# A change to a kernel

A Trainium2 kernel in raw Bass. Each change is traced through the code before it is run; then its result is given, and at the end why.

## The inputs

From the reference program:

~~~python
D_MODEL = 1024
BATCH = 1
SEQ = 512
DEPTH = 1
DEC_BATCH = 8
DEC_SEQ = 8
PAST_LEN = 2048
PAGE_SIZE = 128
D_INNER = 2 * D_MODEL
SSD_HEAD_DIM = 64
SSD_HEADS = D_INNER // SSD_HEAD_DIM
SSD_GROUPS = 8
SSD_STATE = 128
SSD_CONV = 4
SSD_CHUNK = 128
CONV_DIM = D_INNER + 2 * SSD_GROUPS * SSD_STATE
ATT_HEADS = 16
ATT_HEAD_DIM = 64
KV_HEADS = 4
GQA_REP = ATT_HEADS // KV_HEADS
ATT_WIDTH = ATT_HEADS * ATT_HEAD_DIM
KV_WIDTH = KV_HEADS * ATT_HEAD_DIM
MOBA_BLOCK = 256
MOBA_TOPK = 3
Q_BLOCK = 128
ROT_DIM = ATT_HEAD_DIM // 4
ROPE_THETA = 500000.0
MEM_TOKENS = 256
MEM_HEADS = 4
MEM_HEAD_DIM = 256
MEM_WIDTH = MEM_HEADS * MEM_HEAD_DIM
D_FF = 2816
FFN_CONV = 3
N_BRANCH = 3
RMS_EPS = 1e-6
NEG_INF = -1e30
IN_SPLITS = (D_INNER, CONV_DIM, SSD_HEADS, ATT_WIDTH, KV_WIDTH, KV_WIDTH, MEM_WIDTH, N_BRANCH * D_MODEL)
D_IN_PROJ = D_INNER + CONV_DIM + SSD_HEADS + ATT_WIDTH + 2 * KV_WIDTH + MEM_WIDTH + N_BRANCH * D_MODEL
~~~

The reference program's inputs, by name, type and shape:

~~~text
x_prompt: float32 [1, 512, 1024]
x_sample: float32 [8, 8, 1024]
cache_k: float32 [1, 160, 128, 4, 64]
cache_v: float32 [1, 160, 128, 4, 64]
cache_mem_k: float32 [1, 8, 256, 4, 256]
cache_mem_v: float32 [1, 8, 256, 4, 256]
state_ssm: float32 [1, 8, 32, 64, 128]
state_conv: float32 [1, 8, 3, 4096]
state_ffn_conv: float32 [1, 8, 2, 5632]
page_table: int32 [8, 16]
mem_prompt: float32 [1, 256, 1024]
norm1_w: float32 [1, 1024]
w_in: float32 [1, 1024, 11808]
ssd_conv_w: float32 [1, 4, 4096]
ssd_conv_b: float32 [1, 4096]
dt_bias: float32 [1, 32]
a_log: float32 [1, 32]
d_skip: float32 [1, 32]
ssd_norm_w: float32 [1, 2048]
mem_norm_w: float32 [1, 1024]
w_mem_kv: float32 [1, 1024, 2048]
w_ssd_out: float32 [1, 2048, 1024]
w_attn_out: float32 [1, 1024, 1024]
w_mem_out: float32 [1, 1024, 1024]
w_o: float32 [1, 1024, 1024]
norm2_w: float32 [1, 1024]
w_up: float32 [1, 1024, 5632]
ffn_conv_w: float32 [1, 3, 5632]
ffn_conv_b: float32 [1, 5632]
w_down: float32 [1, 2816, 1024]
final_norm_w: float32 [1024]
~~~

## The kernel

This version passes the check below. Parts that the changes do not touch are left out, as marked.

~~~python
from collections import namedtuple
from contextlib import ExitStack
import numpy as np
import concourse.bass as bass
from concourse import mybir
F32 = mybir.dt.float32
F32R = mybir.dt.float32r
ALU = mybir.AluOpType
ACT = mybir.ActivationFunctionType
AX = mybir.AxisListType.X
P = 128
D = 1024
KT = D // P
SEQ = 512
NB, DT = 8, 8
TS = NB * DT
# ... lines 17 to 19 left out
HEADS = 32
GROUPS = 8
GH = HEADS // GROUPS
# ... lines 23 to 44 left out
CST, CST_W = offsets([
    ("ident", P), ("ones", P), ("upto_p", P), ("after_p", P), ("upto_s", TS), ("after_s", TS),
# ... lines 47 to 58 left out
    for G in range(GROUPS):
# ... lines 60 to 84 left out
def build_program(nc, io):
    ctx = ExitStack()
    with ctx:
        def sb(name, shape, dt=F32):
            return ctx.enter_context(nc.sbuf_tensor(name, shape, dt))
        def stage_sb(stack, name, shape, dt=F32):
            return stack.enter_context(nc.sbuf_tensor(name, shape, dt))
        def sem(name):
            return ctx.enter_context(nc.semaphore(name))
# ... lines 94 to 112 left out
        ident, ones = c_("ident"), c_("ones")
        dps = ctx.enter_context(nc.psum_tensor("dps", [P, 2, 2, 512], F32))
        psA = ctx.enter_context(nc.psum_tensor("psA", [P, 512], F32))
        psLE = ctx.enter_context(nc.psum_tensor("psLE", [P, 2, 512], F32))
        psL, psE = psLE[:, 0, :], psLE[:, 1, :]
# ... lines 118 to 166 left out
        def norm_stage(name, src, wname, hi, lo, width=T, ready={}, plain=None, summed=None, meanwhile=None):
# ... lines 168 to 177 left out
            if width == T:
                sp = lambda ap: two(ap)
                ps = psLE[:, :, 0:HALF]
                spans = [(0, 0, HALF), (1, HALF, HALF)]
            else:
                sp = lambda ap: ap
                ps = psLE[:, 0, 0:width]
                spans = [(0, 0, width)]
            def pe_f(pe):
                pe.wait_ge(sq_used, done + kts)
                for b, c0, cw in spans:
                    mm = pe.matmul(psLE[:, b, 0:cw], ones, acc[:, c0:c0 + cw], start=True, stop=True)
# ... lines 190 to 192 left out
                    for s, v in ready.get(k, ()):
                        act.wait_ge(s, v)
                    if k >= 2:
                        act.wait_ge(sq_used, done + k - 1)
                    act.activation(sq[:, k % 2, :], src[:, k, :], ACT.Square).then_inc(sq_ready, 1)
                act.wait_ge(mean_ready, norms + 1)
                act.activation(rs[:], rs[:], ACT.Sqrt).then_inc(root_ready, 1)
                if hi is not None:
                    for k in range(kts):
                        act.wait_ge(t_ready, done + k + 1)
                        act.activation(hi[:, k, 0:width], t[:, k % 2, :], ACT.Copy).then_inc(hi_ready, 1)
            def dve_f(dve):
                link = chains["dve"]
                for waits in ready.values():
                    for s, v in waits:
                        dve.wait_ge(s, v)
                for k in range(kts if summed is None else 0):
                    dve.wait_ge(sq_ready, done + k + 1)
                    if k == 0:
                        dve.tensor_copy(acc[:], sq[:, 0, :]).then_inc(sq_used, 1)
                    else:
                        dve.tensor_tensor(acc[:], acc[:], sq[:, k % 2, :], ALU.add).then_inc(sq_used, 1)
                    dve.wait_ge(sq_used, done + k + 1)
                dve.wait_ge(sum_full, norms + 1)
                dve.tensor_scalar(sp(rs[:]), ps, 1.0 / D, EPS, ALU.mult, ALU.add).then_inc(mean_ready, 1)
                if meanwhile:
                    meanwhile(dve)
                dve.wait_ge(root_ready, norms + 1)
                link(dve.reciprocal(rs[:], rs[:]))
                if hi is None:
                    for k in range(kts):
                        dve.scalar_tensor_tensor(plain[:, k, :], src[:, k, :], f_(wname, k), rs[:],
                                                 ALU.mult, ALU.mult).then_inc(t_ready, 1)
                    return
                for k in range(kts + 1):
                    if k < kts:
                        dve.scalar_tensor_tensor(t[:, k % 2, :], src[:, k, :], f_(wname, k), rs[:],
                                                 ALU.mult, ALU.mult).then_inc(t_ready, 1)
                    if k:
                        dve.wait_ge(hi_ready, done + k)
                        dve.tensor_tensor(lo[:, k - 1, 0:width], t[:, (k - 1) % 2, :], hi[:, k - 1, 0:width].bitcast(F32),
                                          ALU.subtract).then_inc(norm_lo, 1)
                        dve.wait_ge(norm_lo, done + k)
            return Stage(pe_f, act_f, dve_f)
        s0 = ExitStack()
        x_t = stage_sb(s0, "x_t", [P, KT, T])
        def act_load(act):
            for j in range(2):
                half = slice(j * KT // 2, (j + 1) * KT // 2)
                act.dma_start(x_t[:, half, :], io["x_t"][:, half, :]).then_inc(x_in[j], 16)
            act.dma_start(cst[:], io["cst"][:, 0:CST_A]).then_inc(cst_in, 16)
            act.dma_start(fea[:], io["fea"]).then_inc(fea_in, 16)
        def dve_scale(dve):
            link = chains["dve"]
            dve.wait_ge(fea_in, 16)
            for name, w in (("convw", NCV * SCONV), ("convb", NCV), ("ssdn", 16),
                            ("fconvw", FT * FCONV), ("fconvb", FT)):
                a, _ = FEA[name]
                link(dve.tensor_scalar(fea[:, a:a + w], fea[:, a:a + w], 0.5, None, ALU.mult))
        norm1 = norm_stage("norm1", x_t, "norm1", xn_hi, xn_lo, ready={0: ((x_in[0], 16),), KT // 2: ((x_in[1], 16),)},
                           meanwhile=dve_scale)
        s0.close()
        ssd_stack = ExitStack()
        ss = lambda n, s, d=F32: stage_sb(ssd_stack, n, s, d)
        cbuf = ss("cbuf", [P, 2, CW])
        cout = ss("cout", [P, 2, CW])
        cth = ss("cth", [P, CW])
        feat = ss("feat", [P, 2, 6, T])
        xg2, bg2, cg2, zg2 = feat[:, :, 0:2, :], feat[:, :, 2, :], feat[:, :, 3, :], feat[:, :, 4:6, :]
        yg = ss("yg", [P, 2, T])
        btok = ss("btok", [P, P])
        xdt, xdtd, xds = ss("xdt", [P, 256]), ss("xdtd", [P, 256]), ss("xds", [TS, 256])
        l_exp, e_exp = ss("l_exp", [P, 512]), ss("e_exp", [P, 512])
        state = ss("state", [P, 2, 256])
        st_in = ss("st_in", [P, NB, 256])
        bm = ss("bm", [TS, NB, P])
# ... lines 269 to 274 stand in the diff
        acol = ss("acol", [HEADS, 1])
        ssd_stack.close()
        era.close()
        tap_ready, conv_ready = sem("tap_ready"), sem("conv_ready")
        th_ready, feat_ready = sem("th_ready"), sem("feat_ready")
        zth_ready = sem("zth_ready")
        a_full, le_full, rb_ready, exp_ready, tok_ready = (sem(k) for k in ("a_full", "le_full", "rb_ready", "exp_ready", "tok_ready"))
        bm_ready = sem("bm_ready")
        m_ready, y_full, y_free = sem("m_ready"), sem("y_full"), sem("y_free")
        yo_full, ysb_ready = sem("yo_full"), sem("ysb_ready")
        n_full, n_free = sem("n_full"), sem("n_free")
        st_landed, ssm_out = sem("st_landed"), sem("ssm_out")
        gate_ready, gsq_ready, gsum_full, gvar_ready, groot_ready, grs_ready, grs_full = (
            sem(f"g_{k}") for k in ("gate", "sq", "sum", "var", "root", "rs", "rs_full"))
        gt_ready, ghi_ready, glo_ready = sem("gt_ready"), sem("ghi_ready"), sem("glo_ready")
        cs_hi, cs_done = sem("cs_hi"), sem("cs_done")
        def cols(ap2, off, w=1):
            return ap2[:, bass.ds(off, w)]
        def flat(t3):
            return t3[:].rearrange("p k t -> p (k t)")
        def by_seq(ap):
            return ap.rearrange("p (b t) -> p b t", b=NB)
        def per_head(ap):
            return ap.rearrange("p (h d) -> p h d", h=GH)
        def spread(ap, m, w):
            return ap.rearrange("p (h o) -> p h o", o=1).to_broadcast([m, GH, w])
        def over_heads(ap, m, w):
            return ap.rearrange("p (o i) -> p o i", o=1).to_broadcast([m, GH, w])
        STEPS = (0, CH, 1, 2, 3)
        def step_of(s):
            c = STEPS[s]
            m = P if c < CH else TS
            return c, m, slice(c * P, c * P + m)
        def group_heads(G):
            return slice(G * GH, G * GH + GH)
        def tail_at(N, u):
            return N * 2 + u if u < 2 else N + (16 if u == 2 else 24)
        def xg_of(G):
            return xg2[:, G % 2]
        def zg_of(G):
            return zg2[:, G % 2]
        e_seq = e_exp[:, 0:GH * TS].rearrange("p (b h t) -> p h b t", b=NB, h=GH)
        def pe_chunk(pe, G, s):
            c, m, at = step_of(s)
            n = G * 5 + s
            xg, bg, cg = xg_of(G), bg2[:, G % 2], cg2[:, G % 2]
            if s == 0:
# ... lines 322 to 330 stand in the diff
            for j in range(2):
# ... lines 332 to 341 stand in the diff
                      start=False, stop=True).then_inc(le_full, 1)
        def pe_products(pe, G, s, carried):
            c, m, at = step_of(s)
            lv, ev = per_head(l_exp[0:m, 0:GH * m]), per_head(e_exp[:, 0:GH * m])
            for h in range(GH):
                o = psY[(h % 2) * 64:(h % 2) * 64 + 64, (h // 2) * m:(h // 2 + 1) * m]
                pe.matmul(o, xdt[0:m, h * 64:h * 64 + 64], lv[:, h, :], start=True, stop=not carried)
                if carried:
                    pe.matmul(o, state[:, G % 2, h * 64:h * 64 + 64], ev[:, h, :], start=False, stop=True)
        def pe_chunk_out(pe, G, s):
            c, m, at = step_of(s)
            n = G * 5 + s
            if c < CH:
                pe.wait_ge(m_ready, n + 1)
            if n:
                pe.wait_ge(y_free, n)
            if G and s == 0:
                pe.wait_ge(gvar_ready, G)
                pe.wait_ge(gt_ready, 2 * G)
            pe_products(pe, G, s, 0 < c < CH)
            if c < CH:
                pe.matmul(psY[:, 256:512], btok[:], xdtd[:], start=True, stop=True).then_inc(y_full, 1)
                return
            pe.wait_ge(ysb_ready, G + 1)
            for half in range(2):
                for j in range(2):
                    out = psY[:, P + j * P:P + (j + 1) * P].rearrange("p (h f r t) -> p f r h t", h=2, f=2, r=4)[:, half]
                    own = ident.rearrange("p (r h t) -> p r h t", r=4, h=GH)[:, :, 2 * j:2 * j + 2, :]
                    mm = pe.matmul(out, ysb[:, half * 256 + j * P:half * 256 + (j + 1) * P], own, start=True, stop=True)
            mm.then_inc(y_full, 1)
        def pe_past(pe, G):
            n = G * 5 + STEPS.index(CH)
            pe.wait_ge(m_ready, n + 1)
            pe.wait_ge(st_landed, G * 16 + 16)
            for half in range(2):
                for r in range(4):
                    b = half * 4 + r
                    mm = pe.matmul(psE[r * 32:r * 32 + 32, half * 256:half * 256 + 256], e_exp[:, b * 32:(b + 1) * 32],
                                   st_in[:, b, :], start=True, stop=True)
            mm.then_inc(yo_full, 1)
        def pe_round(pe, G, r):
            n = G * 5 + min(r + 3, 5)
# ... lines 384 to 393 stand in the diff
        grow_s = psA[:, 0:TS]
        def pe_gsum(pe, G):
            pe.wait_ge(gsq_ready, G + 1)
            pe.wait_ge(y_free, G * 5 + 5)
            for c in range(CH + 1):
                at = slice(c * P, c * P + P) if c < CH else slice(T - P, T)
                for j in range(2):
                    mm = pe.matmul(gsum[:, c:c + 1], xg_of(G)[:, j, at], ones[:, 0:1], start=(j == 0), stop=(j == 1))
            mm.then_inc(gsum_full, 1)
        def pe_grow(pe, G):
            pe.wait_ge(grs_ready, G + 1)
            if G < GROUPS - 1:
                pe.wait_ge(m_ready, G * 5 + 6)
            else:
                pe.wait_ge(n_free, G * 4 + 4)
            for c in range(CH):
                pe.transpose(grow[:, c, :], grs[:, c:c + 1].to_broadcast([P, P]), ident)
            pe.matmul(grow_s, grs[:, CH:CH + 1].to_broadcast([P, P]), ident[:, P - TS:P], start=True, stop=True).then_inc(grs_full, 1)
        def ahead_tile(G, k):
            return ("in", G + 1, k) if G < GROUPS - 1 else ("gate", 0, k)
        def out_tiles(G, k):
            return OUT_TILES.get(k, ()) if G == OUT_GROUP else ()
        def pe_mixer(pe):
            pe_chunk(pe, 0, 0)
            for G in range(GROUPS):
                for k in range(N_GRP):
                    tile = MIXER_AT[ahead_tile(G, k)]
                    if k < 2 and G + k:
                        pe_dense(pe, tile, xn_hi, xn_lo, part=(0, 5))
                        if k == 0:
                            pe_grow(pe, G - 1)
                        else:
                            pe_past(pe, G)
                        pe_dense(pe, tile, xn_hi, xn_lo, part=(5, KT))
                    else:
                        pe_dense(pe, tile, xn_hi, xn_lo)
                    if k >= 2:
                        pe_round(pe, G, k - 2)
                    if k < 5:
                        pe_chunk_out(pe, G, k)
                    else:
                        pe_gsum(pe, G)
                    if k < 4:
                        pe_chunk(pe, G, k + 1)
                    for m in out_tiles(G, k):
                        pe_dense(pe, MIXER_AT["out", 0, m], y_hi, y_lo, ready=(glo_ready, 1) if m == 0 else None)
                    if k == 5 and G < GROUPS - 1:
                        pe_chunk(pe, G + 1, 0)
        def act_rhs(act, G, s):
            c, m, at = step_of(s)
            n = G * 5 + s
            if n:
                act.wait_ge(le_full, n)
            else:
                act.wait_ge(cs_done, 1)
            if s == 0:
                act.activation(cs_rhs[64:P, :, :], spread(sel[64:P, group_heads(G)], 64, P), ACT.Copy)
            for h in range(GH):
                ins = act.activation(cs_rhs[0:64, h, 0:m], cs_row[:, at].bitcast(F32), ACT.Copy, scale=sel[0:64, G * GH + h:G * GH + h + 1])
            ins.then_inc(rb_ready, 1)
        def act_chunk(act, G, s):
            c, m, at = step_of(s)
            n = G * 5 + s
            act.wait_ge(a_full, n + 1)
            act.activation(btok[0:m, :], psA[0:m, 256:384], ACT.Copy).then_inc(tok_ready, 1)
            act.wait_ge(le_full, n + 1)
            ins = act.activation(l_exp[0:m, 0:GH * m], psL[0:m, 0:GH * m], ACT.Exp)
            if 0 < c < CH:
                ins = act.activation(e_exp[:], psE[:], ACT.Exp)
            elif c == CH:
                ins = act.activation(e_seq, psE[:, 0:GH * TS].rearrange("p (h b t) -> p h b t", h=GH, b=NB), ACT.Exp)
            ins.then_inc(exp_ready, 1)
            if c < CH:
                return
            if G:
                act.wait_ge(n_full, G * 4)
            act.wait_ge(tok_ready, n + 1)
            for b in range(NB):
                at = CST["same_b"][0] + b
                ins = act.activation(bm[:, b, :], btok[0:TS, :], ACT.Copy, scale=cst[0:TS, at:at + 1])
# ... lines 474 to 530 left out
        def act_past(act, G):
            act.wait_ge(yo_full, G + 1)
            act.activation(ysb[:], psE[:], ACT.Copy).then_inc(ysb_ready, 1)
        def act_state_in(act, G):
            if G:
                act.wait_ge(ssm_out, G * 32)
            act.dma_start(st_in[:], io["state_t"][G * P:(G + 1) * P, :].rearrange("n (b q) -> n b q", b=NB)).then_inc(st_landed, 16)
        def act_state_out(act, G):
            act.wait_ge(n_free, G * 4 + 4)
            act.wait_ge(y_free, G * 5 + 5)
            act.dma_start(io["ssm_s"][G * P:(G + 1) * P, :].rearrange("n (b q) -> n b q", b=NB), st_in[:]).then_inc(ssm_out, 16)
# ... lines 542 to 582 left out
        def dve_chunk(dve, link, G, s):
# ... lines 584 to 586 left out
            dve.tensor_tensor(per_head(xdt[0:m, :]), per_head(psA[0:m, 0:256]), spread(dt_tok[0:m, 0, c, group_heads(G)], m, 64), ALU.mult)
            dve.tensor_tensor(per_head(xdtd[:] if c < CH else xds[:]), per_head(psA[0:m, 0:256]),
                              spread(dtdec[0:m, c, group_heads(G)], m, 64), ALU.mult)
            dve.wait_ge(exp_ready, n + 1)
            lv = per_head(l_exp[0:m, 0:GH * m])
            ins = dve.tensor_tensor(lv, lv, over_heads(psA[0:m, 384:384 + m], m, m), ALU.mult)
            cg = cg2[:, G % 2, at]
            if 0 < c < CH:
                ev = per_head(e_exp[:])
                ins = dve.tensor_tensor(ev, ev, over_heads(cg, P, P), ALU.mult)
            elif c == CH:
                cs = cg.rearrange("p (o b t) -> p o b t", o=1, b=NB).to_broadcast([P, GH, NB, DT])
                ins = dve.tensor_tensor(e_seq, e_seq, cs, ALU.mult)
            ins.then_inc(m_ready, 1)
        def dve_chunk_out(dve, link, G, s):
            c, m, at = step_of(s)
            n = G * 5 + s
            dve.wait_ge(y_full, n + 1)
            for j in range(2):
                dsk = cols(fea, G * 2 + (FEA["dskip"][0] + j))
                ins = dve.scalar_tensor_tensor(yg[:, j, at], xg_of(G)[:, j, at], dsk, psY[:, j * m:(j + 1) * m], ALU.mult, ALU.add)
            if c == CH:
                link(ins)
                for hh in range(2):
                    r0, r1 = hh * 64, hh * 64 + 64
                    yv = yg[r0:r1, :, SEQ:T]
                    ov = psY[r0:r1, P:P + 256].rearrange("p (j h t) -> p j h t", j=2, h=2)[:, :, hh, :]
                    ins = dve.tensor_tensor(yv, yv, ov, ALU.add)
            else:
                st = state[:, G % 2, :]
                if c > 0:
                    link(dve.tensor_tensor(per_head(st), per_head(st), spread(tot[:, c * HEADS + G * GH:c * HEADS + G * GH + GH], P, 64), ALU.mult))
                    ins = dve.tensor_tensor(st, st, psY[:, 256:512], ALU.add)
                else:
                    if G >= 2:
                        dve.wait_ge(ssm_out, (G - 1) * 32)
                    ins = dve.tensor_copy(st, psY[:, 256:512])
            ins.then_inc(y_free, 1)
            dve.wait_ge(y_free, n + 1)
        def dve_conv(dve, link, N, u):
            tix = tail_at(N, u)
            n = N * 4 + u
            cb, co = cbuf[:, u % 2, :], cout[:, u % 2, 0:CW - PAD]
            w = lambda j: cols(fea, tix * SCONV + (FEA["convw"][0] + j))
            dve.wait_ge(tap_ready, n + 1)
            for j in range(1, SCONV):
                ins = dve.scalar_tensor_tensor(co, cb[:, j:j + CW - PAD], w(j), co, ALU.mult, ALU.add)
                if j < SCONV - 1:
                    link(ins)
            ins.then_inc(conv_ready, 1)
        def dve_silu(dve, N, u):
            q = N % 2
            n = N * 4 + u
            dst = (xg2[:, q, 0, :], xg2[:, q, 1, :], bg2[:, q, :], cg2[:, q, :])[u]
            co, th = cout[:, u % 2, :], cth
            seqs = lambda a: by_seq(a[:, PBUF:CW])[:, :, 0:DT]
            dve.wait_ge(th_ready, n + 1)
            if u < 2 and N >= 2:
                dve.wait_ge(gsum_full, N - 1)
            dve.scalar_tensor_tensor(dst[:, 0:SEQ], th[:, 0:SEQ], 1.0, co[:, 0:SEQ], ALU.add, ALU.mult)
            dve.scalar_tensor_tensor(by_seq(dst[:, SEQ:T]), seqs(th), 1.0, seqs(co), ALU.add, ALU.mult).then_inc(feat_ready, 1)
            dve.wait_ge(feat_ready, n + 1)
        def dve_z(dve, N, j):
            dve.wait_ge(zth_ready, N * 2 + j + 1)
            par, k0 = MIXER_AT["in", N, 4 + j]
            zg = two(zg_of(N)[:, j, :])
            dve.scalar_tensor_tensor(zg, zg, 1.0, dps[:, par, :, 0:HALF], ALU.add, ALU.mult).then_inc(dense_free[par], 1)
            dve.wait_ge(dense_free[par], k0 + 1)
        def dve_gate(dve, G):
            dve.tensor_tensor(zg_of(G), yg[:], zg_of(G), ALU.mult).then_inc(gate_ready, 1)
            dve.wait_ge(gate_ready, G + 1)
        def dve_variance(dve, G):
            dve.wait_ge(gsum_full, G + 1)
            dve.tensor_scalar(gvar[:], gsum, EPS, None, ALU.add).then_inc(gvar_ready, 1)
        def dve_rstd(dve, G):
            dve.wait_ge(groot_ready, G + 1)
            dve.reciprocal(grs[:], gvar[:]).then_inc(grs_ready, 1)
        def dve_normed(dve, G):
            dve.wait_ge(grs_full, G + 1)
            for j in range(2):
                zg, w = zg_of(G)[:, j, :], cols(fea, G * 2 + (FEA["ssdn"][0] + j))
                zp = zg[:, 0:SEQ].rearrange("p (c i) -> p c i", c=CH)
                dve.scalar_tensor_tensor(zp, zp, w, grow, ALU.mult, ALU.mult)
                dve.scalar_tensor_tensor(zg[:, SEQ:T], zg[:, SEQ:T], w, grow_s, ALU.mult, ALU.mult).then_inc(gt_ready, 1)
        def dve_low(dve, G):
            for j in range(2):
                dve.wait_ge(ghi_ready, G * 2 + j + 1)
                k = (G * 2 + j) % KT
                dve.tensor_tensor(y_lo[:, k, :], zg_of(G)[:, j, :], y_hi[:, k, :].bitcast(F32), ALU.subtract).then_inc(glo_ready, 1)
# ... lines 676 to 690 stand in the diff
                dve_z(dve, G, 1)
                if G:
                    dve_rstd(dve, G - 1)
            else:
                dve_chunk_out(dve, link, G, k - 1)
            if k < 5:
                dve_chunk(dve, link, G, k)
            else:
                dve_gate(dve, G)
                if inner:
                    dve_z(dve, N, 0)
            if G:
                if k == 0:
                    dve_normed(dve, G - 1)
                if k == 1:
                    dve_low(dve, G - 1)
            if k >= 2:
                dve_decay(dve, link, G, k - 2)
            if inner:
                if 1 <= k <= 4:
                    dve_conv(dve, link, N, k - 1)
                if k >= 2:
                    dve_silu(dve, N, k - 2)
            if k >= 2:
                dve_round(dve, G, k - 2)
            if k == 5:
                dve_variance(dve, G)
        def dve_mixer(dve):
            for G in range(GROUPS):
                for k in range(N_GRP):
                    dve_slot(dve, chains["dve"], G, k)
        take(len(MIXER))
        dtv = [feat[0:HEADS, 1, i, :] for i in range(6)]
        da_b = ysb[0:TS, 0:NB * HEADS].rearrange("p (b h) -> p b h", b=NB)
        dt_e, dt_l, dt_t, dt_f = (sem(f"dt_{k}") for k in ("exp", "ln", "tr", "full"))
        dt_n, dt_u, a_neg, dt_tokd, dt_dec = sem("dt_n"), sem("dt_u"), sem("dt_a"), sem("dt_tokd"), sem("dt_dec")
        dtx, dtr, dtn, dte, dtu, dtl = dtv
        cs_tail = slice(384, 384 + TS)
        da_rows = flat(yg)[:, 0:(CH + 1) * P]
        def pe_dt(pe):
            for u in range(2):
                pe_dense(pe, MIXER_AT["in", 0, u], xn_hi, xn_lo)
            pe.wait_ge(dt_f, 1)
            for j, v in enumerate((dtx, dtr)):
                for c in range(CH + 1):
                    m = P if c < CH else TS
                    o = (j * (CH + 1) + c) * HEADS
                    tr = pe.transpose(psA[0:m, o:o + HEADS], v[:, c * P:c * P + m], cst[0:HEADS, CST["ident"][0]:CST["ident"][0] + HEADS])
            tr.then_inc(dt_t, 1)
            pe_dense(pe, MIXER_AT["in", 0, 2], xn_hi, xn_lo)
            pe.wait_ge(dt_tokd, 1)
            da = dt_tok[:, 1, 0:CH, :].rearrange("p c h -> p (c h)")
            pe.matmul(psL[:, 0:CH * HEADS], c_("after_p"), da, start=True, stop=True)
            pe.matmul(psL[0:TS, 128:160], c_("after_s", TS), dt_tok[0:TS, 1, CH, :], start=True, stop=True)
            pe.matmul(psE[:, 0:CH * HEADS], ones, da, start=True, stop=True)
            pe.matmul(psE[:, 128:384], cst[0:TS, CST["ones"][0]:CST["ones"][0] + P], ysb[0:TS, 0:NB * HEADS], start=True, stop=True)
            for c in range(CH + 1):
                m, out = (P, psY[:, c * P:(c + 1) * P]) if c < CH else (TS, psA[:, cs_tail])
                mm = pe.matmul(out, da_rows[0:m, c * P:(c + 1) * P], c_("upto_p") if c < CH else c_("upto_s", TS), start=True, stop=True)
            mm.then_inc(dt_t, 1)
            for u in range(3, N_GRP):
                pe_dense(pe, MIXER_AT["in", 0, u], xn_hi, xn_lo)
        def act_dt(act):
            link = chains["act"]
            act_state_in(act, 0)
            act.wait_ge(dense_full[0], from_one(1))
            act.activation(two(dtx), dps[0:HEADS, 0, :, 0:HALF], ACT.Identity, bias=f_("dtb", p=HEADS)).then_inc(dense_free[0], 1)
            act.activation(acol[:], f_("alog", p=HEADS), ACT.Exp).then_inc(a_neg, 1)
            act.wait_ge(dt_n, 1)
            act.activation(dte, dtn, ACT.Exp).then_inc(dt_e, 1)
            act.wait_ge(dt_u, 1)
            act.activation(dtl, dtu, ACT.Ln).then_inc(dt_l, 1)
            for u in range(2):
                act_conv(act, 0, u)
            act.wait_ge(dt_t, 2)
            act.activation(dec[:, 0:CH, :].rearrange("p c h -> p (c h)"), psL[:, 0:128], ACT.Exp)
            act.activation(dec[0:TS, CH, :], psL[0:TS, 128:160], ACT.Exp)
            act.activation(tot[:], psE[:, 0:384], ACT.Exp).then_inc(dt_dec, 1)
            for dst, r0 in ((cs_row[:], 0), (cs_lhs[64:P, :], 64)):
                act.activation(dst[:, 0:SEQ], psY[r0:r0 + 64, :], ACT.Copy)
                act.activation(dst[:, SEQ:T], psA[r0:r0 + 64, cs_tail], ACT.Copy).then_inc(cs_hi, 1)
            act_tanh(act, 0, 0)
            for u in range(2, 4):
                act_conv(act, 0, u)
                act_tanh(act, 0, u - 1)
            act_rhs(act, 0, 0)
            act_tanh(act, 0, 3)
            act_z(act, 0, 0)
        def dve_dt(dve):
            link = chains["dve"]
            tt = lambda o, a, b, op: link(dve.tensor_tensor(o, a, b, op))
            ts = lambda o, a, s, op: link(dve.tensor_scalar(o, a, s, None, op))
# ... lines 783 to 788 stand in the diff
            dve.scalar_tensor_tensor(sel[64:P, :], ident[64:P, 64:96], -1.0, ident[64:P, 96:P], ALU.mult, ALU.subtract)
            dve.tensor_copy(cs_lhs[0:64, :].rearrange("p (n k) -> p n k", n=9),
                            ones[0:64, 0:64].rearrange("p (o k) -> p o k", o=1).to_broadcast([64, 9, 64]))
            dve.wait_ge(dense_free[0], 1)
            ts(dtr, dtx, 0.0, ALU.max)
            ts(dtn, dtx, -1.0, ALU.mult)
            dve.tensor_tensor(dtn, dtn, dtx, ALU.min).then_inc(dt_n, 1)
            dve.wait_ge(dt_e, 1)
            dve.tensor_scalar(dtu, dte, 1.0, None, ALU.add).then_inc(dt_u, 1)
            dve.wait_ge(dt_l, 1)
            ts(dtu, dtu, 1.0, ALU.subtract)
            ts(dtn, dtu, 0.0, ALU.is_equal)
            tt(dtl, dtl, dtn, ALU.add)
            tt(dtu, dtu, dtn, ALU.add)
            link(dve.reciprocal(dtu, dtu))
            tt(dtl, dtl, dtu, ALU.mult)
            tt(dtl, dtl, dte, ALU.mult)
            tt(dtx, dtl, dtr, ALU.add)
            dve.wait_ge(a_neg, 1)
            link(dve.tensor_scalar(acol[:], acol[:], -1.0, None, ALU.mult))
            dve.tensor_scalar(dtr, dtx, acol[:], None, ALU.mult).then_inc(dt_f, 1)
            dve.wait_ge(dt_t, 1)
            turned = lambda p: psA[0:p, 0:320].rearrange("p (j c h) -> p j c h", j=2, c=CH + 1)
            dve.tensor_copy(dt_tok[:, :, 0:CH, :], turned(P)[:, :, 0:CH, :])
            link(dve.tensor_copy(dt_tok[0:TS, :, CH, :], turned(TS)[:, :, CH, :]))
            four = lambda p, c: dt_tok[0:p, 1, c, :].rearrange("p (o h) -> p o h", o=1).to_broadcast([p, 4, HEADS])
            for c in range(CH + 1):
                p = P if c < CH else TS
                dve.tensor_copy(da_rows[0:p, c * P:(c + 1) * P].rearrange("p (o h) -> p o h", o=4), four(p, c))
            dve.tensor_tensor(da_b, dt_tok[0:TS, 1:2, CH, :].to_broadcast([TS, NB, HEADS]),
                              c_("same_b", TS).rearrange("p (b o) -> p b o", o=1).to_broadcast([TS, NB, HEADS]),
                              ALU.mult).then_inc(dt_tokd, 1)
            dve_conv(dve, link, 0, 0)
            dve_conv(dve, link, 0, 1)
            dve.wait_ge(dt_dec, 1)
            dve.tensor_tensor(dtdec[:, 0:CH, :], dt_tok[:, 0, 0:CH, :], dec[:, 0:CH, :], ALU.mult)
            dve.tensor_tensor(dtdec[0:TS, CH, :], dt_tok[0:TS, 0, CH, :], dec[0:TS, CH, :], ALU.mult)
            dve.wait_ge(cs_hi, 2)
            for low, r0 in ((cs_row, 32), (cs_lhs, 96)):
                part = low[r0:r0 + 32, :]
                dve.tensor_tensor(part[:, 0:SEQ], psY[r0:r0 + 32, :], part[:, 0:SEQ].bitcast(F32), ALU.subtract)
                ins = dve.tensor_tensor(part[:, SEQ:T], psA[r0:r0 + 32, cs_tail], part[:, SEQ:T].bitcast(F32), ALU.subtract)
            ins.then_inc(cs_done, 1)
            dve.wait_ge(cs_done, 1)
            dve_silu(dve, 0, 0)
            dve_conv(dve, link, 0, 2)
            dve_silu(dve, 0, 1)
            dve_conv(dve, link, 0, 3)
            dve_silu(dve, 0, 2)
            dve_silu(dve, 0, 3)
            dve_z(dve, 0, 0)
        def act_states_out(act):
            act.dma_start(io["tails"], flat(tails)).then_inc(out_done, 16)
            act.wait_ge(ssm_out, GROUPS * 32)
            act.wait_ge(out_done, 16)
        merged_done, merges = sem("merged_done"), [0]
        def merge_stage(name):
            st = ExitStack()
            gth = stage_sb(st, f"{name}_gth", [P, 2, T])
            tmp = stage_sb(st, f"{name}_tmp", [P, 2, T])
            st.close()
            n0 = take(2 * KT)
            before = merges[0] * KT
            merges[0] += 1
            def pe_f(pe):
                with pe.Fori(0, KT // 2) as i:
                    for u in range(4):
                        gate = u % 2 == 0
                        pe_dense(pe, slot(n0, u, i, 4), xn_hi if gate else y_hi, xn_lo if gate else y_lo)
            def act_f(act):
                with act.Fori(0, KT // 2) as i:
                    for u in (0, 2):
                        par, k0 = slot(n0, u, i, 4)
                        act.wait_ge(merged_done, i * 2 + before)
                        act.wait_ge(dense_full[par], from_one(k0 + 1))
# ... lines 864 to 940 left out
        def rope(dve, link, dst, n_done, n_rot, banks=psLE):
# ... lines 942 to 946 left out
        def pe_rot(pe, src, mat, done, banks=psLE):
# ... lines 948 to 950 left out
        def pe_kv(pe):
# ... lines 952 to 964 left out
            for c in range(CH):
                bank = psA if c < 2 else psY
# ... lines 967 to 970 left out
            for half in range(2):
                for j in range(2):
                    mm = pe.matmul(psA[half * TS:half * TS + TS, j * P:(j + 1) * P], vs[:, j, SEQ:T], ident, start=True, stop=True)
# ... lines 974 to 999 left out
        def dve_kv(dve):
# ... lines 1001 to 1011 left out
            dve.tensor_copy(v_tok[:, 0:2, :], psA[:].rearrange("p (c f) -> p c f", c=2))
            dve.tensor_copy(v_tok[:, 2:4, :], psY[:].rearrange("p (c f) -> p c f", c=2)).then_inc(vt_copied, 1)
            dve.wait_ge(vt_full, 2)
            dve.tensor_copy(v_new[:], psA[:, 0:256]).then_inc(vt_copied, 1)
# ... lines 1016 to 1020 left out
        def pair_bank(t, i):
            return psLE if i % 2 else dps[:, slot(n_q, t)[0]]
        def turn_bank(n):
            return psY if n else psA
# ... lines 1025 to 1039 left out
        def pe_scores_q(pe, t, i):
# ... lines 1041 to 1045 left out
            w, at = (i + 1) * P, slice(i * P, (i + 1) * P)
            for n, (a, b) in enumerate(((q_hi2, k_hi), (q_lo2, k_hi), (q_hi2, k_lo))):
                for hh in range(2):
                    rows = slice(hh * 64, hh * 64 + 64)
                    pe.matmul(bank[:, hh, 0:w], a[rows, q, at], b[rows, j, 0:w], start=(n == 0), stop=False)
# ... lines 1051 to 1157 left out
        def dve_sample_q(dve, t):
            j, u = t // 4, t % 4
            for g in range(2):
                rows, col = slice(g * 64, g * 64 + 64), g * 32 + u * DT
                ins = dve.tensor_copy(qbd[rows, j, :, col:col + DT], by_seq(qk2[rows, t % 2, SEQ:T]))
# ... lines 1163 to 1270 left out
        def pe_own_values(pe):
            pe.wait_ge(own_tc, 1)
            for b in range(NB):
                rows = slice(b % 2 * TS, b % 2 * TS + TS)
                for kv in range(4):
                    at = slice(kv * 32, kv * 32 + 32)
                    mm = pe.matmul(dps[at, spare, b % 2, b // 2 * 64:(b // 2 + 1) * 64], pt_own[rows, b // 2, at], v_new[rows, kv * 64:kv * 64 + 64],
                                   start=True, stop=True)
            mm.then_inc(own_pv, 1)
        def pe_scores(pe, n):
# ... lines 1281 to 1283 left out
            for m in range(2):
                mm = pe.matmul(psLE[m * 64:m * 64 + 64, n % 2, :].rearrange("p (k t) -> p k t", k=4), qbd[:, m, n // CHUNKS, :],
                               pages[n % DEEP][:, :, m * P:(m + 1) * P], start=True, stop=True)
            mm.then_inc(b_s, 1)
        def pe_turn(pe, n):
# ... lines 1289 to 1291 left out
            for k in range(4):
                mm = pe.transpose(psA[:, k * P:(k + 1) * P], sc[:, n % 2, k * P:(k + 1) * P], ident)
            mm.then_inc(b_t, 1)
        def pe_values(pe, n):
# ... lines 1296 to 1300 left out
            for k in range(4):
                blk = (c * 4 + k) // 2
                for kv in range(4):
                    at = slice(kv * 32, kv * 32 + 32)
# ... lines 1305 to 1353 left out
        def act_exp(act, n):
# ... lines 1355 to 1358 left out
            for j in range(2):
                at = slice(j * 256, j * 256 + 256)
                blk = 2 * c + j
                ins = act.activation(sc[:, n % 2, at], psLE[:, n % 2, at], ACT.Exp, bias=nbm[:, b, blk:blk + 1],
                                     accum_out=ssum[:, b, blk:blk + 1])
            ins.then_inc(b_exp, 1)
        def act_turned_s(act, n):
# ... lines 1366 to 1368 left out
            act.activation(pt_s[:, n % 2, :], psA[:], ACT.Copy).then_inc(b_tc, 1)
# ... lines 1370 to 1416 left out
        def dve_scores(dve, n):
            b, c = divmod(n, CHUNKS)
            dve.wait_ge(b_s, n + 1)
            blk = psLE[:, n % 2, :].rearrange("p (n k) -> p n k", n=2)
# ... lines 1421 to 1498 left out
        def pe_mem(pe):
# ... lines 1500 to 1505 left out
            for kt in range(2):
                for j in range(KT):
# ... lines 1508 to 1510 left out
                    bank = psA if r % 2 == 0 else psY
# ... lines 1512 to 1528 left out
        def dve_mem(dve):
            for r in range(4):
                dve.wait_ge(vmt_full, r + 1)
                bank = psA if r % 2 == 0 else psY
# ... lines 1533 to 1550 left out
        def h_bank(i):
            return psY[:] if i == "sample" else (psL, psE)[i % 2]
        def quarter(half, r):
            return slice(r * 32, r * 32 + 32), slice(half * MEM, half * MEM + MEM)
        def pe_scores_h(pe, h, i):
            bank = h_bank(i)
            if i == "sample":
# ... lines 1558 to 1561 left out
                for half in range(2):
                    for kt in range(2):
                        for r in range(4):
                            rows, at = quarter(half, r)
                            mm = pe.matmul(bank[rows, at], apart[:, kt, half * 4 + r, :], kc[:, half * 4 + r, kt, :],
# ... lines 1567 to 1576 left out
        def pe_turn_h(pe, h, i):
# ... lines 1578 to 1583 left out
            if i == "sample":
                for half in range(2):
                    for kk in range(2):
                        at = (half * 2 + kk) * P
                        mm = pe.transpose(psA[:, at:at + P], mps[:, half, kk * P:(kk + 1) * P], ident)
            else:
                for kk in range(2):
                    mm = pe.transpose(psA[:, kk * P:(kk + 1) * P], mp[:, i, kk * P:(kk + 1) * P], ident)
            mm.then_inc(h_a, 1)
        def pe_values_s(pe, h):
            pe.wait_ge(h_ac, h_step(h, "sample") + 1)
            pe.wait_ge(vc_in, h * 16 + 16)
            for half in range(2):
                for kk in range(2):
                    for r in range(4):
                        rows, at = quarter(half, r)
                        mm = pe.matmul(psY[rows, at], mpts[:, half, kk, rows], vc[:, half * 4 + r, kk, :], start=(kk == 0), stop=(kk == 1))
            mm.then_inc(h_pvs, 1)
        def pe_values_h(pe, h):
            pe.wait_ge(h_ac, h_step(h, 3) + 1)
            for dt in range(2):
                at = h * MEM + dt * P
                for kk in range(2):
                    mm = pe.matmul((psL, psE)[dt], vm[:, kk, at:at + P], mpt[:, kk, :], start=(kk == 0), stop=(kk == 1))
                mm.then_inc(h_pv, 1)
        def pe_out_s(pe, h):
            pe.wait_ge(h_mo, h + 1)
            own = ident.rearrange("p (r t) -> p r t", r=4)[:, :, 0:DT]
            for dt in range(2):
                for half in range(2):
                    at = dt * TS + half * 32
                    mm = pe.matmul(psA[:, at:at + 32].rearrange("p (r t) -> p r t", r=4), mo[:, half, dt * P:(dt + 1) * P], own,
# ... lines 1616 to 1656 left out
        def act_exp_h(act, h, i):
            act.wait_ge(h_max, h_step(h, i) + 1)
            if i == "sample":
                for half in range(2):
                    c = CH + half
                    ins = act.activation(mps[:, half, :], psY[:, half * MEM:(half + 1) * MEM], ACT.Exp, bias=mnm[:, c:c + 1], accum_out=msum[:, c:c + 1])
# ... lines 1663 to 1665 left out
        def act_turned_h(act, h, i):
            act.wait_ge(h_a, h_step(h, i) + 1)
            if i == "sample":
                act.activation(mpts[:].rearrange("p f k q -> p (f k q)"), psA[:], ACT.Copy).then_inc(h_ac, 1)
            else:
                act.activation(mpt[:, :, i * P:(i + 1) * P], psA[:, 0:2 * P].rearrange("p (k q) -> p k q", k=2), ACT.Copy).then_inc(h_ac, 1)
        def act_h(act):
# ... lines 1673 to 1675 left out
            for h in range(4):
# ... lines 1677 to 1698 left out
                for dt in range(2):
                    act.wait_ge(h_pv, h * 2 + dt + 1)
                    act.activation(y_hi[:, 2 * h + dt, 0:SEQ], (psL, psE)[dt], ACT.Copy).then_inc(h_hi, 1)
                act.wait_ge(h_o, h + 1)
                act.activation(y_hi[:, 2 * h:2 * h + 2, SEQ:T], psA[:, 0:2 * TS].rearrange("p (d t) -> p d t", d=2), ACT.Copy).then_inc(h_ohi, 1)
# ... lines 1704 to 1709 left out
        def dve_norm_h(dve, link, h, i):
            dve.wait_ge(h_exp, h_step(h, i) + 1)
            at = slice(CH, CH + 2) if i == "sample" else slice(i, i + 1)
            link(dve.reciprocal(mrc[:, at], msum[:, at]))
            if i == "sample":
                for half in range(2):
                    c = CH + half
                    ins = dve.tensor_scalar(mps[:, half, :], mps[:, half, :], mrc[:, c:c + 1], None, ALU.mult)
# ... lines 1718 to 1720 left out
        def dve_h(dve):
            link = chains["dve"]
            dve.memset(apart[:], 0.0).then_inc(apart_clear, 1)
            for h in range(4):
# ... lines 1725 to 1734 left out
                for dt in range(2):
                    dve.wait_ge(h_hi, h * 2 + dt + 1)
                    k = 2 * h + dt
                    dve.tensor_tensor(y_lo[:, k, 0:SEQ], (psL, psE)[dt], y_hi[:, k, 0:SEQ].bitcast(F32), ALU.subtract).then_inc(h_lo, 1)
                dve.wait_ge(h_ohi, h + 1)
                dve.tensor_tensor(y_lo[:, 2 * h:2 * h + 2, SEQ:T], psA[:, 0:2 * TS].rearrange("p (d t) -> p d t", d=2),
# ... lines 1741 to 1893 left out
        def act_out(act):
            act.dma_start(io["ftails"], ftails[:].rearrange("p n k -> p (n k)")).then_inc(out_done, 16)
            for part in range(4):
                act.wait_ge(norm_sems[5], y_from + 2 * part + 2)
                at = slice(2 * part, 2 * part + 2)
# ... lines 1899 to 1907 left out
        def split(pool, i, par):
# ... lines 1909 to 1913 left out
            for piece in range(4):
                at = slice(piece * D // 4, (piece + 1) * D // 4)
# ... lines 1916 to 2055 left out
    def add(w, column, row=0):
# ... lines 2057 to 2112 left out
def constants():
# ... lines 2114 to 2120 left out
    put("ones", np.ones((P, P)))
# ... lines 2122 to 2140 left out
    cos, sin = np.ones((P, T)), np.zeros((P, T))
# ... lines 2142 to 2150 left out
def per_feature(inp):
# ... lines 2152 to 2158 left out
    def rows(a, tiles):
# ... lines 2160 to 2168 left out
    put("convw", rows(inp["ssd_conv_w"][0], NCV))
    put("convb", column(inp["ssd_conv_b"][0]))
    put("hist", rows(inp["state_conv"][0].reshape(NB * PAD, -1), NCV))
    put("fconvw", rows(inp["ffn_conv_w"][0], 2 * FT))
    put("fconvb", column(inp["ffn_conv_b"][0]))
    put("fhist", rows(inp["state_ffn_conv"][0].reshape(NB * FPAD, -1), 2 * FT))
    return out
def kernel(**inputs):
# ... lines 2177 to 2179 left out
    data = {
# ... lines 2181 to 2185 left out
        "state_t": inp["state_ssm"][0].reshape(NB, GROUPS, GH, 64, P).transpose(1, 4, 0, 2, 3).reshape(GROUPS * P, -1),
# ... lines 2187 to 2207 left out
    def parts(a, rows):
        return a[:rows], a[rows:]
# ... lines 2210 to 2213 left out
    ssm_p = got["ssm_p"].reshape(GROUPS, P, GH, 64).transpose(0, 2, 3, 1).reshape(1, 1, HEADS, 64, P)
    ssm_s = got["ssm_s"].reshape(GROUPS, P, NB, GH, 64).transpose(2, 0, 3, 4, 1).reshape(1, NB, HEADS, 64, P)
# ... lines 2216 to 2223 left out
~~~

## The check

Each version is built for the chip and then run in the instruction-level simulator with its race detector on. The run must end, and the outputs must be finite and agree with the reference within bounds. A version can fail by a data race, a semaphore race, a deadlock, NaN or inf, wrong values, a read of memory that it has not written, or a refusal by the build. The simulator fills memory that was never written with NaN and refuses most reads of bytes that still belong to an earlier tile.

## Change 1, to the kernel above

~~~diff
--- before.py
+++ after.py
@@ -269,6 +269,7 @@
         ysb = ss("ysb", [P, 512])
         cs_lhs, cs_row, cs_rhs = ss("cs_lhs", [P, T], F32R), ss("cs_row", [64, T], F32R), ss("cs_rhs", [P, GH, P], F32R)
         eye_r, late_p, late_s = ss("eye_r", [P, P], F32R), ss("late_p", [P, P], F32R), ss("late_s", [TS, TS], F32R)
+        ones_top = ss("ones_top", [P, P], F32R)
         sel = ss("sel", [P, HEADS])
         dtdec = ss("dtdec", [P, CH + 1, HEADS])
         gvar, grs = ss("gvar", [P, CH + 1]), ss("grs", [P, CH + 1])
@@ -322,9 +323,6 @@
                 pe.wait_ge(feat_ready, G * 4 + 4)
             if n:
                 pe.wait_ge(m_ready, n)
-            rounds = G * 4 + max(s - 2, 0)
-            if rounds:
-                pe.wait_ge(n_free, rounds)
             if G and s == 1:
                 pe.wait_ge(gt_ready, 2 * G)
             pe.matmul(psA[0:m, 384:384 + m], bg[:, at], cg[:, at], start=True, stop=True)
@@ -332,10 +330,13 @@
                 pe.transpose(psA[0:m, j * P:(j + 1) * P], xg[:, j, at], ident)
             pe.transpose(psA[0:m, 256:384], bg[:, at], ident).then_inc(a_full, 1)
             pe.wait_ge(rb_ready, n + 1)
+            rounds = G * 4 + max(s - 2, 0)
+            if rounds:
+                pe.wait_ge(n_free, rounds)
             if c > 0:
                 if s == 2:
                     pe.wait_ge(ysb_ready, G + 1)
-                pe.matmul(per_head(psE[:, 0:GH * m]), cs_lhs[0:64, 0:P], cs_rhs[0:64, :, 0:m], start=True, stop=True)
+                pe.matmul(per_head(psE[:, 0:GH * m]), ones_top[:], cs_rhs[:, :, 0:m], start=True, stop=True)
             late = late_p if c < CH else late_s
             pe.matmul(per_head(psL[0:m, 0:GH * m]), cs_lhs[:, at], cs_rhs[:, :, 0:m], start=True, stop=False)
             pe.matmul(per_head(psL[0:m, 0:GH * m]), eye_r[0:m, 0:m], over_heads(late[0:m, 0:m], m, m),
@@ -384,10 +385,9 @@
             pe.wait_ge(m_ready, n)
             if r == 0:
                 pe.wait_ge(bm_ready, G + 1)
-            if G * 4 + r:
-                pe.wait_ge(n_free, G * 4 + r)
-            for b in (2 * r, 2 * r + 1):
-                mm = pe.matmul(psA[:, (b % 2) * 256:(b % 2) * 256 + 256], bm[:, b, :], xds[:], start=True, stop=True)
+            for half in range(2):
+                rows = slice(half * 32, half * 32 + 32)
+                mm = pe.matmul(psLE[:, half, 0:256], bm[rows, half * 4 + r, :], xds[rows, :], start=True, stop=True)
             mm.then_inc(n_full, 1)
         gsum = psY[:, 0:CH + 1]
         grow = psY[:].rearrange("p (c i) -> p c i", c=CH)
@@ -676,15 +676,15 @@
         def dve_decay(dve, link, G, r):
             if r == 0:
                 dve.wait_ge(yo_full, G + 1)
-            for b in (2 * r, 2 * r + 1):
+            for b in (r, r + 4):
                 at = (CH + b) * HEADS + G * GH
                 st = per_head(st_in[:, b, :])
                 ins = dve.tensor_tensor(st, st, spread(tot[:, at:at + GH], P, 64), ALU.mult)
             link(ins)
         def dve_round(dve, G, r):
             dve.wait_ge(n_full, G * 4 + r + 1)
-            sv = st_in[:, 2 * r:2 * r + 2, :].rearrange("p b q -> p (b q)")
-            dve.tensor_tensor(sv, sv, psA[:], ALU.add).then_inc(n_free, 1)
+            sv = st_in[:].rearrange("p (f r) q -> p f r q", f=2)[:, :, r, :]
+            dve.tensor_tensor(sv, sv, psLE[:, :, 0:256], ALU.add).then_inc(n_free, 1)
         def dve_slot(dve, link, G, k):
             N, inner = G + 1, G < GROUPS - 1
             if k == 0:
@@ -783,6 +783,8 @@
             dve.memset(cbuf[:, :, 0:PAD], 0.0)
             dve.wait_ge(cst_in, 16)
             dve.tensor_copy(eye_r[:], ident)
+            dve.tensor_copy(ones_top[0:64, :], ones[0:64, :])
+            dve.tensor_scalar(ones_top[64:P, :], ones[64:P, :], 0.0, None, ALU.mult)
             dve.tensor_scalar(late_p[:], c_("upto_p"), 1.0, -NEG, ALU.subtract, ALU.mult)
             dve.tensor_scalar(late_s[:], c_("upto_s", TS), 1.0, -NEG, ALU.subtract, ALU.mult)
             dve.tensor_tensor(sel[0:64, :], ident[0:64, 0:32], ident[0:64, 32:64], ALU.add)
~~~

### Trace

1. Hunks in order.
 - Allocation: `ones_top`, [P, P] F32R, 512 B per partition, on `ssd_stack`.
 - `pe_chunk`: the `n_free` wait moves from before the `psA` writes to after `rb_ready`; the psE matmul now uses `ones_top[:]` with all of `cs_rhs`, so K goes from 64 to 128.
 - `pe_round`: the wait on `n_free` is removed; the output moves from `psA` to `psLE[:, half, 0:256]` (banks psL and psE); operands are 32 rows of `bm` and `xds`, with b = half*4 + r.
 - `dve_decay`: b is r and r+4.
 - `dve_round`: reads `psLE[:, :, 0:256]` and updates `st_in` blocks r and r+4.
 - `dve_dt`: two DVE writes fill `ones_top`.

2. Who fills `ones_top`, and is the product the same? Rows 0:64 receive ones and rows 64:P receive ones times 0.0, so all 128 rows are written by DVE after `cst_in`, beside `eye_r`. PE reaches the E matmul only after `pe_dt`'s `dt_f` and `dt_tokd` waits, whose increments DVE issues later in the same function. DVE's queue is strict FIFO by the Trainium skill's PSUM page. The old stationary, `cs_lhs[0:64, 0:P]`, was a copy of ones, so rows 0:64 give the same sum. Rows 64:P of `cs_rhs` hold `spread(sel[64:P, ...])`, written for all P columns at s == 0 of each group; they are finite, so zero weights add zero. Both operands are F32R. This closes.

3. Is the K=32 split right numerically? `bm[:, b, :]` is `btok` scaled by `same_b` column b, nonzero only for the 8 tokens of sequence b, given `by_seq` packs b outermost. For r=0: half 0 has b=0, tokens 0..7, inside rows 0:32; half 1 has b=4, tokens 32..39, inside rows 32:64. For r=3: b=3 is tokens 24..31 and b=7 is tokens 56..63. Every nonzero row stays. Starts of 0 and 32 are legal row groups, and the two row tiles write two different banks, so the row-tile restriction of the Trainium skill's PSUM page does not bite.

4. Do the DVE shapes agree? `"p (f r) q -> p f r q"` with f=2 gives r of size 4; selecting r leaves [P, 2, 256], blocks r and r+4. `psLE[:, :, 0:256]` is [P, 2, 256], with block r in psL and r+4 in psE. The decay covers the same blocks before the add and is linked. One PSUM input only. Indices close.

5. Does moving the `n_free` wait expose `psA` in `pe_chunk`? Rounds no longer touch `psA`. Earlier readers are DVE's `xdt`, `xdtd` and `l_exp` products, ahead of `m_ready`, and ACT's `btok` copy, which precedes `exp_ready` and hence `m_ready`; the `m_ready` n wait stands. `grow_s` in `psA` is covered by the `gt_ready` wait at s == 1. For L and E, the moved wait comes before either is written: s=3 waits `n_free` G*4+1, s=4 waits G*4+2, and s=0 of the next group waits for all four. This closes.

6. Can a round overwrite L or E of a chunk before ACT has read them? Slot k on PE issues round k-2, then chunk_out k, then chunk k+1. Round 0 waits `m_ready` G*5+3, which follows the DVE product of step 2, which waits `exp_ready` of step 2, which follows ACT's reads of psL and psE. Round 1 waits G*5+4 for step 3; round 2 waits G*5+5 for step 4. `pe_past` in psE was read by `act_past` before `ysb_ready`, on which chunk s=2 waits. These close.

7. Can a round overwrite the previous round before DVE reads it, now that the wait is gone? DVE's slot k issues chunk_out k-1, then `dve_chunk(k)` with `m_ready`, and only near the end `dve_round(k-2)`.
 - Round 1 on PE waits `m_ready` G*5+4, raised in DVE slot 3, after round 0's add in slot 2. Ordered.
 - Round 2 waits G*5+5, raised in slot 4, after round 1's add in slot 3. Ordered.
 - Round 3 computes n = G*5 + min(6, 5) = G*5+5, the same value as round 2. That increment is by `dve_chunk(G, 4)` in DVE slot 4, ahead of `dve_round(G, 2)` in the same slot. Not ordered by it.

8. Does some other PE wait between rounds 2 and 3 order it? With G=0:
 - `pe_chunk_out(0, 4)` waits `m_ready` 5 and `y_free` 4; `y_free` 4 comes from `dve_chunk_out` step 3 at the start of DVE slot 4, before round 2's add.
 - Slot 4 issues no `pe_chunk`, since `k < 4` is false, so the relocated `n_free` wait does not occur there.
 - Slot 5's `pe_dense` then waits for a bank of `dps`. Its body is left out. Two parities exist, so its predecessor on the bank should be tile k=3, a conv tile whose taps DVE consumes in `dve_conv(N, 3)` in slot 4. That call also precedes `dve_round(0, 2)`, so ACT's work ahead of those taps cannot depend on round 2's add. The next tile, k=4, is released by `dve_z(N, 0)` in DVE slot 5, after the add, but it lies on the other parity.
 No printed edge leads from the `n_free` 3 increment to PE's round 3.

9. Consequence, G=0: DVE waits `n_full` 3, then reads `psLE[:, :, 0:256]` for round 2. PE, holding only `m_ready` 5, may write the same columns of psL and psE for round 3 at that time. DVE still has decay, conv and SiLU work ahead of its add, while PE has one chunk_out and one dense tile. It is a write against a read in the same bank and quadrants. The removed `pe.wait_ge(n_free, G * 4 + r)` was what ordered r=3; its value for G=0 was 3.

10. Remaining places: the first round of the next group follows chunk s=0, which waits for all four rounds. `pe_grow` of the last group waits `n_free` G*4+4. All increments still happen, so no cycle appears. Added space is 512 B.

11. Weighing: arithmetic, shapes and the other orderings hold. The unordered pair, round 3's write against round 2's read of `psLE`, stands at G=0 and a happens-before detector would flag it regardless of timing. The residual doubt is an edge hidden in the left-out dense or ACT lines. A data race is forecast.

Verdict before the run: it fails with a data race (chance of passing: 10 in 100).

### Result

The version failed with a data race.

~~~text
PsumBankConflict: PSUM bank conflict (core 0): PE WRITE(psLE) and the earlier DVE READ(psLE) both use PSUM bank 5, partitions 0-31, and nothing orders them: the earlier instruction is DVE instruction #151 and engine PE is only synchronized with DVE instructions through #143.
Prior Instruction I-15034 : DVE TensorTensor wait:S[n_full]>=3 out=[dt.float32@st_in_set+512:[[2048, 128], [1024, 2], [1, 256]]] in=[dt.float32@st_in_set+512:[[2048, 128], [1024, 2], [1, 256]], dt.float32@psLE_set:[[1024, 128], [512, 2], [1, 256]]] op=AluOpType.add  update:S[n_free]++1
Current Instruction I-2952 :  PE Matmult wait:S[m_ready]>=5 out=[dt.float32@psLE_set:[[1024, 128], [1, 256]]] in=[dt.float32@xds_set:[[256, 32], [1, 256]], dt.float32@bm_set+384:[[1024, 32], [1, 128]]] start_tensor_calc=True stop_tensor_calc=True tile_size=(32, 128) tile_position=(0, 0) 
~~~

## Trying a fix

Steps 7 to 9 found it: the PE write held only by `m_ready` >= 5 is round 3, and DVE #151, waiting `n_full` >= 3, is round 2's add. A repair can make round 3 wait for `n_free` G*4+3; `pe_round`, before its first write, is the place.

~~~diff
--- before.py
+++ after.py
@@ -386,4 +386,6 @@
             if r == 0:
                 pe.wait_ge(bm_ready, G + 1)
+            else:
+                pe.wait_ge(n_free, G * 4 + r)
             for half in range(2):
                 rows = slice(half * 32, half * 32 + 32)
~~~

Each later round now waits for the previous add, so round 3 follows DVE #151's read; round 0 is already behind the `n_free` wait of chunk 0. The kernel before the change held the same counts at the same place, and DVE raises them without needing the round that waits, so no deadlock is expected. The remaining risk is a later stage in left-out lines that reuses `psLE` after the last group's round 3. Chance of passing: 88 in 100.

The patched version passed the check.

The run confirms that ordering round 3 after round 2's add removes the reported conflict, and no fault shows in its place; the patched version was not run on a chip. The patch cures the fault. What a repair must make is that order; the wait on `n_free` is one way to make it. Its waits for rounds 1 and 2 repeat an order that `m_ready` already gives, so it gives up no permitted overlap. `ones_top`, the 32-row split and the moved wait stay, though none was run alone.

## Why change 1 failed

A wait on another engine's use of a buffer may be dropped only where the waits that remain already follow the last such use. The clamp in `n = G * 5 + min(r + 3, 5)` breaks that for the last round alone. Before the change, the wait on `n_free` in `pe_round` guarded `psA` in the same way.

A chip would be exposed too: the Trainium skill's PSUM page says that a TensorE write and a VectorE read of one bank and quadrant at once raise `PSUM_COLLISION` and return wrong data. Whether they overlap in time was not run.

The trace in hindsight. The forecast was right, and by the real cause. Steps 7 to 9 decided it. Step 8 rested partly on left-out `pe_dense` and ACT lines for the `dps` parity; the message settles that doubt for the first group, since it finds nothing that orders the pair there. The message shows one pair, of G=0, and the `dps` edges of the other groups rest on left-out lines. The patched version keeps `ones_top`, the 32-row split and the moved wait in `pe_chunk` and passes, which agrees with steps 2 to 6 in the simulator.

To carry over. When a wait is dropped because another semaphore seems to imply it, tabulate the values of the waits that remain ahead of the write for every trip, clamped last trips included, and check that at least one of them counts an increment that can come only once the buffer's last use has completed.
